# A change to a kernel

A Trainium2 kernel in raw Bass. Each change is traced through the code before it is run; then its result is given, and at the end why.

## The inputs

From the reference program:

~~~python
D_MODEL = 1024
BATCH = 1
SEQ = 256
DEPTH = 2
GRID_W = 64
CTX_LEN = 256
N_Q_HEADS = 8
N_KV_HEADS = 2
GQA_GROUP = N_Q_HEADS // N_KV_HEADS
HEAD_DIM = 64
WINDOW = 128
ATT_BLOCK = 128
ROPE_BASE = 10000.0
Q_DIM = N_Q_HEADS * HEAD_DIM
KV_DIM = N_KV_HEADS * HEAD_DIM
SG_GROUPS = 8
SG_HEAD = 64
SG_WIDTH = SG_GROUPS * SG_HEAD
SG_CHUNK = 128
EVEN_IN = Q_DIM + 2 * KV_DIM + 2 * SG_WIDTH
EVEN_MIX = Q_DIM + SG_WIDTH
CONV_WIDTH = D_MODEL
CONV_K = 3
N_GROUPS = 4
EXPERTS_PER_GROUP = 8
N_EXPERTS = N_GROUPS * EXPERTS_PER_GROUP
TOP_K_IN_GROUP = 2
EXPERT_HIDDEN = D_MODEL // 2
MOE_BLOCK = 128
N_EVEN = (DEPTH + 1) // 2
N_ODD = DEPTH // 2
EPS = 1e-6
NEG_INF = -1e30
FNET_GROUPS = 4
FNET_GROUP_DIM = 128
FNET_WIDTH = FNET_GROUPS * FNET_GROUP_DIM
NA_HEADS = 8
NA_HEAD_DIM = 64
NA_WIDTH = NA_HEADS * NA_HEAD_DIM
NA_KH = 8
NA_KW = 16
NA_SCALE = NA_HEAD_DIM ** -0.5
MLA_HEADS = 8
MLA_Q_LORA = 256
MLA_KV_LORA = 128
MLA_NOPE_DIM = 64
MLA_ROPE_DIM = 32
MLA_V_DIM = 64
def setup_inputs(seed=0):
    out = dict(first_inputs(seed))
    for name, value in second_inputs(seed + 1).items():
        if name != "x":
            out[name + "_2"] = value
    return out
def setup_inputs(seed=0):
    import zlib
    import numpy as np
    out = dict(_drawn_inputs(seed))
    spreads = {}
    factors = {'attn_sink': 8.0,
     'b_router_group': 8.0,
     'b_router_expert': 6.199,
     'c_ctx_2': 3.522,
     'ln_in_g_2': 2.775,
     'b_mod_2': 3.321,
     'mla_q_norm_g_2': 8.0,
     'mla_kv_norm_g_2': 8.0,
     'w_qr_2': 5.008,
     'na_rpb_2': 8.0}
    for name, (base, spread) in spreads.items():
        noise = np.random.default_rng([zlib.crc32(name.encode()), seed]).standard_normal(out[name].shape)
        drawn = base * np.exp(spread * noise) if base else spread * noise
        out[name] = jnp.asarray(drawn.astype(out[name].dtype))
    for name, factor in factors.items():
        out[name] = (out[name] * factor).astype(out[name].dtype)
    return out
~~~

## The kernel

This version passes the check below. Parts that the changes do not touch are left out, as marked.

~~~python
import math
from contextlib import ExitStack
import concourse.bass as bass
import numpy as np
from concourse import mybir
F32 = mybir.dt.float32
I32 = mybir.dt.int32
U32 = mybir.dt.uint32
ALU = mybir.AluOpType
ACT = mybir.ActivationFunctionType
AXX = mybir.AxisListType.X
P = 128
D = 1024
KD = D // P
T = 256
TB = T // P
HEADS = 8
NMOD = 6 * KD
EXPERTS, GROUPS = 32, 4
# ... lines 20 to 27 left out
EPS1, EPS2 = 1e-6, 1e-5
# ... lines 29 to 34 left out
HOT, HOT_C, COLD_C = 4, 64, 32
OVER_ORDER = (0, 3, 1, 4, 2, 5)
UNITS = HOT // 2 + (EXPERTS - HOT) // 4
# ... lines 38 to 44 left out
for _x in MERGES[:-2] + [("B", 8), ("G", 8)]:
# ... lines 46 to 56 left out
FIRST = {}
_at = 0
for _name, _n in STAGES:
# ... lines 60 to 93 left out
CONTEXT_STEPS = {
    "in_a": 1, "in_b": 1, "in_c": 1, "in_d": 1, "in_e": 1, "d0": 1, "a1": 3, "b1": 7, "c1": 3, "d1": 3,
    "a2": 1, "b2": 2, "c2": 2, "d2": 2, "a3": 1, "b3": 1, "c3": 1, "d3": 2, "a4": 5, "b4": 2, "c4": 6, "d4": 4,
    "a5": 5, "b5": 4, "c5": 4, "d5": 4, "a6": 2, "b6": 2, "c6": 2, "d6": 2, "a7": 2, "b7": 2, "c7": 2, "d7": 2, "a8": 2, "b8": 2,
    "c8": 2, "d8": 3, "n1_1b": 1, "a9": 2, "b9": 2, "c9": 2, "d9": 1,
# ... lines 99 to 105 stand in the diff
def lin_order():
    one = lambda name, who, a=0: [(name, a + j, w) for j, w in enumerate(who)]
    out = one("even_q", "DDDD") + one("even_k", "D") + one("even_v", "D") + one("even_rope", "DDDDD")
    out += one("even_u", "AAAA") + one("even_z", "AA") + one("even_gate", "DD") + one("even_out", "D" * KD)
    out += one("route0", "D") + one("turn0", "AAAA") + one("rank0", "D") + one("rows0", "DD")
# ... lines 111 to 128 left out
NORMS = ["n1_0", "n2_0", "n1_1", "n2_1", "final", "ln_in",
         "cq0", "ckv0", "ln1_0", "ln2_0", "cq1", "ckv1", "ln1_1", "ln2_1"]
SHIFTED = ("ln1_0", "ln2_0", "ln1_1", "ln2_1")
# ... lines 132 to 142 stand in the diff
    if _n[:2] in ("n1", "n2") or _n == "ln2_1":
        _o += KD
ATT, _u = {}, 0
for _n, _q in [(n, 2) for n in ("even", "na0", "mla0", "na1", "mla1")]:
    ATT[_n] = (_q, _u)
    _u += _q * HEADS
PAIR_HEADS = (0, 1, 4, 5)
def side_order():
    out = []
    out += [(("mean", "in"), "D"), (("var", "in"), "A")]
    run = lambda name, who: [((name, j), w) for j, w in enumerate(who)]
# ... lines 154 to 166 left out
    for i in range(3 * KD):
        out += [(("gate", i), "A"), (("branch", i), "D")]
# ... lines 169 to 183 stand in the diff
    else:
        _bank = 4 + _plain % 2
        _plain += 1
    SBEFORE.append(max((g for g, b in enumerate(SBANK) if b == _bank), default=None))
    SBANK.append(_bank)
QTILES, QRING = 8, 4
QUARTERS = []
for _stage, _tiles in (("l0_na", 128), ("l0_low", 32), ("l0_up", 28), ("l0_merge", 0), ("l0_out", 64)):
    _q = [(places(_stage, "E")[t // TILES], t % TILES // QTILES) for t in range(0, _tiles, QTILES)]
    QUARTERS += [_q[i] for i in (3, 0, 2, 1)] if _stage == "l0_up" else _q
    if _stage == "l0_merge":
# ... lines 195 to 197 left out
        QUARTERS += [_u(u) for c in range(9) for u in (UNIT_AT["G", c], UNIT_AT["B", c], UNIT_AT["G", c] + 1)]
FFN_QUARTER = len(QUARTERS)
# ... lines 200 to 206 stand in the diff
        return i // 3, i % 3
    c, r = divmod(i - PLAIN, 2)
# ... lines 209 to 235 left out
def build_program(nc, stream, par, tab_a, tab_b, wsp_d, xt, ctx2t, out):
    with ExitStack() as ctx:
        def sb(name, shape, dt=F32):
            return ctx.enter_context(nc.sbuf_tensor(name, shape, dt))
        def sem(name):
            return ctx.enter_context(nc.semaphore(name))
        ring = sb("ring", [P, RING, STRIP])
        X = sb("X", [P, KD, 2 * T])
        A = sb("A", [P, KD, 2 * T])
        par_sb = sb("par_sb", [P, N_PAR])
        tab_sb = sb("tab_sb", [P, max(N_TA, N_TC)])
        MOD = sb("MOD", [P, 4, NMOD, 2])
        MODP = sb("MODP", [P, 2, NMOD, 2])
        GSC = sb("GSC", [P, 5, KD])
# ... lines 250 to 256 stand in the diff
        SM = sb("SM", [P, 2, HEADS])
        ES = sb("ES", [P, 2, HEADS])
        BN = sb("BN", [P, TB, 10])
        FLAG = sb("FLAG", [P, 2], I32)
        ORDI = sb("ORDI", [P, 2, EXPERTS], I32)
        SMX, SNM, SSM = sb("SMX", [P, 2]), sb("SNM", [P, 2, 2]), sb("SSM", [P, 2, 2])
        work = sb("work", [P, 17152])
        spill = nc.dram_tensor("spill", (P, 2 * 5120), F32, kind="Internal").ap()
        bank = [ctx.enter_context(nc.psum_tensor(f"bank{i}", [P, 512], F32)) for i in range(8)]
        def par_(name, a=0, n=None):
            o, full = PAR[name]
            return par_sb[:, o + a:o + (full if n is None else a + n)]
# ... lines 269 to 277 left out
        def wk(at, *shape):
            return cut(work[:, at:at + int(np.prod(shape))], shape)
        def tk(at, *shape):
            return cut(tab_sb[:, at:at + int(np.prod(shape))], shape)
        ident, ones, before = par_("ident"), par_("ones"), par_("before")
        SQ, MEAN, RSTD, RSTD2 = wk(15360, 2, 512), wk(16128, T), wk(16896, T), wk(14336, 2 * T)
# ... lines 284 to 306 left out
        MK = wk(0, KD, 512)
        YB = [wk(6144 + 2048 * b, 4, 512) for b in range(3)]
# ... lines 309 to 314 stand in the diff
        GATE, UP, PARTS, PSUM2 = wk(11264, 4, P), wk(11776, 4, P), tk(1280, 6, P), tk(2048, P)
        pieces = lambda at: wk(at, 2, T)
# ... lines 317 to 335 left out
        cNQ, cNK, cV = wk(S0, 4, T), wk(S0 + 1024, 4, T), wk(S0 + 2048, TB, 512)
        cPT = wk(S0 + 3072, 4, P)
        cLOW, cLSQ, cV2, cPT2 = wk(S0, 4, T), wk(S0 + 1024, 3, T), wk(S0 + 1024, TB, 512), wk(S0 + 2048, 4, P)
# ... lines 339 to 342 left out
        cX, cA = X[:, :, T:2 * T], A[:, :, T:2 * T]
        par_in, x_in, taba_in, tabb_in, wsp_in = (sem(n) for n in ("par_in", "x_in", "taba_in", "tabb_in", "wsp_in"))
        ctx2_in, out_sent = sem("ctx2_in"), sem("out_sent")
        strip_in = [[sem(f"strip{h}_in{i}") for i in range(RING)] for h in "ab"]
        strip_used = sem("strip_used")
        silc_ready, eps_ready = sem("silc_ready"), sem("eps_ready")
        lin_ready = sem("lin_ready")
# ... lines 350 to 356 stand in the diff
        wsum_ready, wsum_used, wsum_last = sem("wsum_ready"), sem("wsum_used"), sem("wsum_last")
        ffn_scalar, ffn_vector = sem("ffn_scalar"), sem("ffn_vector")
        at_s, at_nm, at_p, at_t, at_ptc = (sem(n) for n in ("at_s", "at_nm", "at_p", "at_t", "at_ptc"))
        at_pn, at_pv, at_y, at_es = (sem(n) for n in ("at_pn", "at_pv", "at_y", "at_es"))
        z_var, z_std, z_norm, sg_ready = (sem(n) for n in ("z_var", "z_std", "z_norm", "sg_ready"))
        rt_exp_in, rt_exp, rt_mask = (sem(n) for n in ("rt_exp_in", "rt_exp", "rt_mask"))
        route_made = sem("route_made")
        cv_ready, a_ready, kr_copied, rope_done = (sem(n) for n in ("cv_ready", "a_ready", "kr_copied", "rope_done"))
        ranks_moved = [sem(f"o{l}_ranks_moved") for l in range(2)]
        dve_own = sem("dve_own")
        xg_ready, ge_ready, spt_ready, gath_ready = (sem(n) for n in ("xg_ready", "ge_ready", "spt_ready", "gath_ready"))
        gate_ready, up_ready, sil_ready, hid_ready = (sem(n) for n in ("gate_ready", "up_ready", "sil_ready", "hid_ready"))
        htr_ready, he_ready, y_ready, y_copied = (sem(n) for n in ("htr_ready", "he_ready", "y_ready", "y_copied"))
        comb_ready, res_added = sem("comb_ready"), sem("res_added")
# ... lines 371 to 376 left out
        c_lin = sem("c_lin")
        c_taken = {"D": sem("c_taken_by_vector"), "A": sem("c_taken_by_scalar")}
        c_xsum, c_centered, c_sq, c_sqsum = (sem(n) for n in ("c_xsum", "c_centered", "c_sq", "c_sqsum"))
        c_normed, c_a_ready, c_x_done = sem("c_normed"), sem("c_a_ready"), sem("c_x_done")
        c_nm, c_pn, c_kr = sem("c_nm"), sem("c_pn"), sem("c_kr")
        c_tab_in, c_spilled, c_back = sem("c_tab_in"), sem("c_spilled"), sem("c_back")
# ... lines 383 to 396 left out
        def wait_ctx(eng, *key):
            g = SGROUP[key]
            eng.wait_ge(c_taken[STAKER[g]], STAKEN[g])
# ... lines 400 to 448 left out
        def _(sp):
# ... lines 450 to 453 left out
            for l in range(2):
                for _, n, _, done in units():
                    for m in range(3):
                        base = FIRST[f"moe{l}"] + 3 * done + m * n
# ... lines 458 to 521 left out
        def _(pool):
# ... lines 523 to 535 left out
            for l in range(2):
                saved = spill[:, 5120 * l:5120 * l + 5120]
# ... lines 538 to 552 left out
        def _(pe):
# ... lines 554 to 568 left out
            def mm(o, w, x, start, stop, tells=False, place=None):
                return pay(pe.matmul(o, w, x, start=start, stop=stop, tile_position=place), tells)
            def turn(o, x, tells=False):
# ... lines 572 to 596 left out
            def context():
                quarter, freed = {}, {"l1_na": 8, "l1_low": 2, "l1_up": 2}
                def ctile(stage, n, width=1):
                    m = QUARTER[places(stage, "E")[n // TILES], n % TILES // QTILES]
                    if m not in quarter:
                        pe.wait_ge(c_in[m % QRING], 16 * (m // QRING + 1))
                        quarter[m] = cring[:, m % QRING, :]
                    at = n % QTILES
                    return quarter[m][:, at * P:(at + width) * P]
# ... lines 606 to 616 left out
                def free(stage, tiles):
                    n = tiles // QTILES - freed.get(stage, 0)
                    owed.extend([(c_used, 1)] * n)
                    freed[stage] = tiles // QTILES
                def cgroup(*key):
                    g = SGROUP[key]
                    h = SBEFORE[g]
                    if h is not None:
                        pe.wait_ge(c_taken[STAKER[h]], STAKEN[h])
                    return bank[SBANK[g]]
                def clinear(key, n, lhs, rhs, K, after=None, rows=P):
                    b = cgroup(*key)
                    for k in range(K):
                        m = mm(b[0:rows, 0:n], lhs(k), rhs(k), k == 0, k == K - 1, tells=k == K - 1)
                        if after:
                            after(k)
                    m.then_inc(c_lin, 1)
# ... lines 634 to 645 left out
                for blk in range(TB):
                    clinear(("f", blk), 512, lambda k: cA[:, k, blk * P:(blk + 1) * P], lambda k: ctile("l0_na", 4 * k, 4), KD,
                            after=(lambda k: free("l0_na", 4 * k + 4)) if blk else None)
# ... lines 649 to 665 left out
                for blk in range(TB):
                    clinear(("nv", blk), 512, lambda k: cA[:, k, blk * P:(blk + 1) * P], lambda k: ctile("l0_na", 96 + 4 * k, 4), KD,
                            after=(lambda k: free("l0_na", 96 + 4 * k + 4)) if blk else None)
# ... lines 669 to 757 left out
                for j in range(KD):
# ... lines 759 to 766 left out
                    m.then_inc(c_lin, 1)
                    yield
                yield from norm_sums("ln2")
                pe.wait_ge(c_a_ready, 4 * KD)
                for j in range(4):
# ... lines 772 to 788 stand in the diff
                    for e in range(2):
                        m = mm(b[:, e * T:(e + 1) * T], ctile("l1_up", 16 + 2 * i + e), cLOW[:, 2, :], True, True, tells=e == 1)
                    m.then_inc(c_lin, 1)
                    if i % 2:
                        free("l1_up", 16 + 4 * (i // 2) + 4)
                        yield
                for blk in range(TB):
                    clinear(("mv1", blk), 512, lambda k: cLOW[:, 2, blk * P:(blk + 1) * P], lambda k: ctile("l1_up", 24, 4), 1)
# ... lines 797 to 800 left out
            def beside(slot):
                side(thread, slot)
# ... lines 803 to 822 left out
            def seven(l, stage, q, x, i, last, rows, sums, late=None):
# ... lines 824 to 838 left out
                for p in order:
# ... lines 840 to 846 left out
                    for t in range(n):
# ... lines 848 to 850 left out
                            m.then_inc(wsum_used, 1)
                        if end:
# ... lines 853 to 884 stand in the diff
            def pair_stats(name, l):
                i = SHIFTED.index(name)
                at = lambda c: slice(c * HALF, (c + 1) * HALF)
                total = lambda b, x, c, end: mm(bank[b][:, at(c)], ones, x, False, end, tells=end and c == 0)
# ... lines 889 to 892 left out
                wait_taken(pe, f"down{l}", 7)
                total(6, X[:, KD - 1, at(0)], 0, True).then_inc(sum_ready, 1)
# ... lines 895 to 1024 left out
            def unit(l, u):
# ... lines 1026 to 1078 left out
                if U:
                    pe.wait_ge(res_added, 4 * U)
                if u + 1 < UNITS:
                    pe.wait_ge(xg_ready, U + 2)
# ... lines 1083 to 1088 stand in the diff
            def over_pass(q, p, first, came, used_sem):
                def combine(i, product):
                    pe.wait_ge(q["spt_ready"], i + (17 * p + 1))
                    for r in range(4):
                        pe.wait_ge(q["res_added"], i * 4 + (70 * p + r + 1))
# ... lines 1094 to 1218 left out
                    used()
            norm("n2_1", T)
# ... lines 1221 to 1230 stand in the diff
                w = kw = T
                modulated = lambda n: lambda k: pe.wait_ge(a_ready, KD * (2 * l + n) + k + 1)
# ... lines 1233 to 1362 left out
        def _(act):
# ... lines 1364 to 1369 left out
            def context():
                def ctake(*key):
                    g = SGROUP[key]
                    act.wait_ge(c_lin, g + 1)
                    return bank[SBANK[g]][:, :]
                def steps(n):
                    for _ in range(n):
                        yield
                flat = lambda v: v.rearrange("p a b -> p (a b)")
                def norm(name):
                    i = LNS[name]
                    yield
                    yield
                    act.wait_ge(c_centered, i + 1)
                    act.activation(SUMS[name][4], cX, ACT.Square).then_inc(c_sq, 1)
                    yield
                    act.activation(SUMS[name][3], ctake("var", name)[:, 0:T], ACT.Sqrt, bias=EPS[:, 1:2], scale=1.0 / D)\
                       .then_inc(c_taken["A"], 1)
                    yield
                    act.wait_ge(c_normed, (1, 3, 4)[i])
                    for k in range(KD):
                        act.activation(cA[:, k, :], cX[:, k, :], ACT.Identity, bias=FB[:, k, 1:2], scale=FG[:, k, 1:2])\
                           .then_inc(c_a_ready, 1)
                    yield
# ... lines 1394 to 1410 left out
                def attend(name, n, scale, pt):
                    u0 = UNIT0[name]
                    for t in range(n + 3):
                        if t < n:
                            act.wait_ge(c_nm, u0 + t + 1)
                            b = ctake("s", name, t)
                            for e in range(2):
                                m = act.activation(cPR[t % 3][:, e, :], b[:, e * T:(e + 1) * T], ACT.Exp, bias=SNM[:, t % 2, e:e + 1],
                                                   scale=scale, accum_out=SSM[:, t % 2, e:e + 1])
# ... lines 1420 to 1462 left out
                for j in range(KF):
                    if j >= 2:
                        wait_ctx(act, "ffu", j - 2)
                    act.activation(cSB[:, j % 2, :], ctake("ffg", j)[:, 0:T], ACT.Silu).then_inc(c_taken["A"], 1)
                    yield
                    yield
                yield from steps(2 * KD)
                yield from norm("ln2")
                saved = spill[:, 5120:2 * 5120]
# ... lines 1472 to 1489 stand in the diff
                                   ctake("mk1", i)[0:64, :].rearrange("p (a b) -> p a b", b=T), ACT.Copy).then_inc(c_taken["A"], 1)
                    if i == 3:
                        wait_ctx(act, "mk1", 3)
                        act.wait_ge(c_kr, 3)
                        act.dma_start(saved[0:MLA_ROWS, 3072:5120].rearrange("p (a b) -> p a b", b=T), cA[0:MLA_ROWS, :, :])\
                            .then_inc(c_spilled, 16)
                    if i % 2:
                        yield
                yield from steps(1)
                wait_ctx(act, "mv1", 1)
                act.dma_start(saved[:, 2048:3072].rearrange("p (a b) -> p a b", b=512), cV3).then_inc(c_spilled, 16)
                yield
            thread = context()
# ... lines 1503 to 1509 stand in the diff
                        come(k)
                    if mean:
                        act.wait_ge(xc_ready, NXC[name] + k + 1)
                    if base + k >= 2:
                        act.wait_ge(sq_used, base + k - 1)
                    act.activation(SQ[:, (base + k) % 2, 0:w], x(k), ACT.Square).then_inc(sq_ready, 1)
                act.wait_ge(sq_used, base + NCHUNK[name])
                act.activation(RSTD if w == T else RSTD2, bank[6][:, 0:w], ACT.Sqrt, bias=EPS[:, eps:eps + 1], scale=1.0 / dim)\
                   .then_inc(std_ready, 1)
            def shifts(name, out_, halves):
                for k in range(KD):
                    act.wait_ge(mid_ready, NMID[name] + k + 1)
# ... lines 1522 to 1524 left out
            def norm(name, w, shift, come=None, slot=None):
                squares(name, w, lambda k: X[:, k, 0:w], come=come)
                if slot:
                    beside(slot)
                shifts(name, lambda k: A[:, k, 0:w], [(0, w, shift)])
# ... lines 1530 to 1580 left out
            def attention(name, scale, PR, PT, sink=False):
# ... lines 1582 to 1589 left out
                for t in range(nb * HEADS + 4):
                    if t % 2:
                        turned(t - 2)
                    if t < nb * HEADS:
# ... lines 1594 to 1598 left out
                        act.activation(PR[:, g % 3, :], score_bank(name, g)[:, :], ACT.Exp, bias=NM[:, pb, h:h + 1],
                                       scale=scale, accum_out=SM[:, pb, h:h + 1]).then_inc(at_p, 1)
# ... lines 1601 to 1692 left out
            norm("n1_1", T, lambda k: mod(1, 0, k, 0), come=lambda k: act.wait_ge(res_added, 4 * (UNITS - 1) + k // 2 + 1),
                 slot="n1_1b")
            for j in range(3 * KD):
                c = j // 3
                if j % 3 < 2:
                    if c >= 2 and j % 3 == 0:
                        act.wait_ge(cv_ready, c - 1)
                    act.activation((BG, CG)[j % 3][:, c % 2, :], take("odd_in", j, T), ACT.Copy).then_inc(taken["A"], 1)
                if j % 4 == 3:
# ... lines 1702 to 1709 stand in the diff
            assert next(thread, None) is None
            for l in range(2):
                w = kw = T
                for j in range(4):
                    act.activation(FU[:, j, :], take(f"dft{l}", j, T), ACT.Copy).then_inc(taken["A"], 1)
                last_taken(act, f"idft{l}")
                for j in range(4):
                    act.activation(NK[:, j, 0:kw], take(f"nk{l}", j, kw), ACT.Copy).then_inc(taken["A"], 1)
                for j in range(kw // P):
                    act.activation(V2[:, j, :], take(f"nv{l}", j, 512), ACT.Copy).then_inc(taken["A"], 1)
# ... lines 1720 to 1755 left out
        def _(dve):
            own = [0]
            def link(ins):
                own[0] += 1
                ins.then_inc(dve_own, 1)
                dve.wait_ge(dve_own, own[0])
# ... lines 1762 to 1773 left out
            def context():
                def ctake(*key):
                    g = SGROUP[key]
                    dve.wait_ge(c_lin, g + 1)
                    return bank[SBANK[g]][:, :]
                def steps(n):
                    for _ in range(n):
                        yield
# ... lines 1782 to 1784 left out
                def norm(name, g, b, shift, scale, l=0):
                    i = LNS[name]
                    xs, sqs, mu, rstd, sq = SUMS[name]
                    dve.reduce_sum(xs, by_k(cX), AXX).then_inc(c_xsum, 1)
                    yield
                    dve.tensor_scalar(mu, ctake("mean", name)[:, 0:T], 1.0 / D, None, ALU.mult).then_inc(c_taken["D"], 1)
                    wait_ctx(dve, "mean", name)
                    dve.tensor_tensor(cX, cX, over_k(mu), ALU.subtract).then_inc(c_centered, 1)
                    yield
                    dve.wait_ge(c_sq, (1, 4, 5)[i])
                    dve.reduce_sum(sqs, by_k(sq), AXX).then_inc(c_sqsum, 1)
                    yield
                    wait_ctx(dve, "var", name)
                    link(dve.reciprocal(rstd, rstd))
                    one = MODP[:, l, scale:scale + KD, 1]
                    dve.tensor_tensor(FG[:, :, 1], one, par_(*g), ALU.mult)
                    link(dve.tensor_tensor(FB[:, :, 1], one, par_(*b), ALU.mult))
                    link(dve.tensor_tensor(FB[:, :, 1], FB[:, :, 1], MOD[:, 2 + l, shift:shift + KD, 1], ALU.add))
                    dve.tensor_tensor(cX, cX, over_k(rstd), ALU.mult).then_inc(c_normed, 1)
                    yield
                    dve.wait_ge(c_normed, (1, 3, 4)[i])
                    for k in range(0 if l else KD):
                        dve.wait_ge(c_a_ready, (0, 2 * KD)[i] + k + 1)
                        dve.tensor_scalar(cX[:, k, :], cX[:, k, :], par_(g[0], g[1] + k, 1), par_(b[0], b[1] + k, 1),
                                          ALU.mult, ALU.add).then_inc(c_x_done, 1)
                    x_done_at[0] += 0 if l else KD
                    dve.wait_ge(c_x_done, x_done_at[0])
                    yield
# ... lines 1813 to 1871 left out
                rot = slice(64, 96)
# ... lines 1873 to 1889 left out
                        dve.tensor_tensor(cMG[:, o, :], s, p, ALU.mult).then_inc(c_taken["D"], 1)
# ... lines 1891 to 1893 left out
                        dve.tensor_tensor(cMG[:, o, :], cMG[:, o, :], cRT[:, b % 2, :], ALU.add).then_inc(c_taken["D"], 1)
                    yield
                def outer(stage, gate, pause):
                    for j in range(KD):
# ... lines 1898 to 1900 left out
                        dve.scalar_tensor_tensor(cX[:, j, :], cX[:, j, :], ALPHA, cRT[:, j % 2, :], ALU.mult, ALU.add)\
                           .then_inc(c_taken["D"], 1)
# ... lines 1903 to 1906 left out
                yield from norm("ln1", ("ln1_g", 0, KD), ("ln1_b", 0, KD), 24, 32)
                for j in range(KF):
                    yield
                    wait_ctx(dve, "ffg", j)
                    dve.tensor_tensor(cHB(j), cSB[:, j % 2, :], ctake("ffu", j)[:, 0:T], ALU.mult).then_inc(c_taken["D"], 1)
# ... lines 1912 to 1928 stand in the diff
                    yield
            thread = context()
            def beside(slot):
                side(thread, slot)
            def root(name, w):
                dve.wait_ge(std_ready, NSTAT[name] + 1)
# ... lines 1935 to 1937 left out
            def norm(name, w, x, out_, halves):
                r = root(name, w)
                for k in range(NCHUNK[name]):
                    for lo, hi, s in halves:
# ... lines 1942 to 1952 stand in the diff
                dve.tensor_tensor(FG[:, :, 0], one, par_(*g), ALU.mult)
                link(dve.tensor_tensor(FB[:, :, 0], one, par_(*b), ALU.mult))
                link(dve.tensor_tensor(FB[:, :, 0], FB[:, :, 0], MOD[:, 2 + l, shift:shift + KD, 0], ALU.add))
            def spread(name, scaled):
                i = SHIFTED.index(name)
                dve.wait_ge(sum_ready, 3 * i + 3)
                link(dve.tensor_scalar(MEAN[:, 0:T], bank[6][:, 0:T], 1.0 / D, None, ALU.mult))
                link(dve.tensor_tensor(DEV2, MEAN[:, 0:T], bank[6][:, 0:T], ALU.mult))
                dve.wait_ge(sum_ready, 3 * i + 4)
                dve.tensor_tensor(RSTD, bank[5][:, 0:T], DEV2, ALU.subtract).then_inc(var_ready, 1)
                def even(k):
                    dve.tensor_tensor(X[:, k, 0:T], X[:, k, 0:T], MEAN[:, 0:T], ALU.subtract).then_inc(xc_ready, 1)
# ... lines 1965 to 1967 left out
                for k in range(KD):
                    if k + 2 < KD:
                        even(k + 2)
                    dve.wait_ge(xc_ready, KD + (SHIFT_BY + KD) * i + SHIFT_BY + k + 1)
                    scaled(k).then_inc(mid_ready, 1)
            def layer_norm(name, g, b, l, shift, scale):
# ... lines 1974 to 1980 stand in the diff
                    for k in range(KD):
                        dve.tensor_tensor(X[:, k, 0:T], X[:, k, 0:T], RSTD[:, 0:T], ALU.mult).then_inc(mid_ready, 1)
# ... lines 1983 to 1985 left out
            def scale_x(k, g, b):
                dve.wait_ge(a_ready, done_x[0] + k + 1)
                dve.tensor_scalar(X[:, k, 0:T], X[:, k, 0:T], par_(g[0], g[1] + k, 1), par_(b[0], b[1] + k, 1),
                                  ALU.mult, ALU.add).then_inc(x_done, 1)
# ... lines 1990 to 2006 stand in the diff
                    if t < nb * HEADS:
                        g, b, h = u0 + t, t // HEADS, t % HEADS
# ... lines 2009 to 2083 left out
                dve.tensor_tensor(C[:, 3, :], part[:, 2, :], low[:, 2, :], ALU.add).then_inc(taken["D"], 1)
# ... lines 2085 to 2088 left out
                dve.tensor_tensor(C[:, 0:3, :], part, high[:, 0:3, :], ALU.add).then_inc(taken["D"], 1)
# ... lines 2090 to 2102 left out
                return dve.scalar_tensor_tensor(GSC[:, slot, :], MOD[:, which, first:first + KD, s], 1.0, g, ALU.add, ALU.mult)
            def residual(stage, j, n, gate):
                dve.scalar_tensor_tensor(X[:, j, 0:n], take(stage, j, n), gate, X[:, j, 0:n], ALU.mult, ALU.add)\
# ... lines 2106 to 2112 stand in the diff
            take_mods(0, 0, 0, 0, 4)
            gain(0, 0, 8, 0, par_("g1", 0, KD))
            link(gain(1, 0, 8, 1, par_("g1", 0, KD)))
            norm("n1_0", 2 * T, lambda k: X[:, k, :], lambda k: A[:, k, :],
# ... lines 2117 to 2237 left out
            def moe(l):
# ... lines 2239 to 2292 left out
                dve.tensor_copy(MS, r[:, 64:96]).then_inc(taken["D"], 1)
# ... lines 2294 to 2337 left out
                    dve.tensor_copy(ROWS[:, 2 * j:2 * j + 2, :].rearrange("p a b -> p (a b)"), b[:, :]).then_inc(taken["D"], 1)
                wait_taken(dve, f"rows{l}", 1)
# ... lines 2340 to 2345 stand in the diff
                    unit(l, u, g2)
                dve.wait_ge(res_added, 4 * UNITS * (l + 1))
# ... lines 2348 to 2394 left out
            gain(4, 1, 32, 0, par_("g2", KD, KD))
            for j in range(KD):
                residual("odd_out", j, T, MOD[:, 1, 16 + j, 0:1])
# ... lines 2398 to 2408 stand in the diff
            def modulate(l, shift, scale, w):
                for k in range(KD):
                    for s in range(w // T):
                        m = dve.tensor_scalar(A[:, k, s * T:(s + 1) * T], X[:, k, s * T:(s + 1) * T],
                                              MODP[:, l, scale + k, s:s + 1], MOD[:, 2 + l, shift + k, s:s + 1],
                                              ALU.mult, ALU.add)
                    m.then_inc(a_again, 1)
# ... lines 2416 to 2501 left out
                        dve.scalar_tensor_tensor(X[:, j, 0:T], p, g, X[:, j, 0:T], ALU.mult, ALU.add).then_inc(taken["D"], 1)
# ... lines 2503 to 2518 left out
            for l in range(2):
                w = kw = T
                for j in range(TB):
                    dve.tensor_copy(FT[:, j, :], take(f"f{l}", j, 512)).then_inc(taken["D"], 1)
# ... lines 2523 to 2531 left out
                    dve.tensor_scalar(NQ[:, j, 0:w], take(f"nq{l}", j, w), 0.125, None, ALU.mult).then_inc(taken["D"], 1)
# ... lines 2533 to 2539 left out
                    dve.tensor_copy(LOW[:, j, 0:n], take(f"low{l}", j, n)).then_inc(taken["D"], 1)
# ... lines 2541 to 2545 left out
                rot, far = slice(64, 96), slice(96, 128)
# ... lines 2547 to 2560 left out
                    dve.tensor_copy(V2[:, j, :], take(f"mv{l}", j, 512)).then_inc(taken["D"], 1)
# ... lines 2562 to 2569 left out
                            dve.tensor_tensor(MG[:, o, 0:w], s, take(f"merge{l}", j + 1, w), ALU.mult).then_inc(taken["D"], 1)
# ... lines 2571 to 2620 left out
def _fm(w):
    K, N = w.shape
    return w.reshape(K // P, P, N // P, P).transpose(2, 0, 1, 3).reshape(-1, P, P)
def _tm(w):
    K, N = w.shape
# ... lines 2626 to 2779 left out
~~~

## The check

Each version is built for the chip and then run in the instruction-level simulator with its race detector on. The run must end, and the outputs must be finite and agree with the reference within bounds. A version can fail by a data race, a semaphore race, a deadlock, NaN or inf, wrong values, a read of memory that it has not written, or a refusal by the build. The simulator fills memory that was never written with NaN and refuses most reads of bytes that still belong to an earlier tile. The race detector takes semaphore waits and drains, with what follows from them, as order. Queue order serves between TensorE's matmuls and transposes, except in the row-tile case below; on another engine it does not order a compute instruction's write after an earlier compute instruction's read, whatever the distance. It also counts as data races, when nothing orders them, two engines on one PSUM bank and 32-partition quadrant, reads included; two matmuls from different row tiles of one tiling mode into one bank and quadrant; and two Pool instructions in which different Q7 cores both read or both write the same 16 partitions, the cores being counted from each operand's start partition. A wait on an engine's compute instruction covers its earlier compute instructions. Most reads of SBUF or PSUM bytes last written under another tensor's name are refused, padding included.

## Change 1, to the kernel above

~~~diff
--- before.py
+++ after.py
@@ -99,7 +99,7 @@
     "a10": 1, "b10": 2, "c10": 2, "d10": 4, "a11": 4, "b11": 1, "c11": 2, "d11": 4, "a12": 1, "b12": 1,
     "d12": 1, "a13": 4, "b13": 2, "c13": 2, "d13": 4, "a14": 4, "b14": 2, "c14": 2, "d14": 4, "a15": 3,
     "b15": 1, "c15": 2, "d15": 3, "a16": 3, "b16": 1, "c16": 2, "d16": 2, "a17": 2, "b17": 2, "c17": 2,
-    "d17": 1, "final_b": 3, "final_c": 5,
+    "d17": 5, "final_b": 1, "final_c": 9,
 }
 HALF = T // 2
 EARLY = 2
@@ -132,11 +132,12 @@
 SHIFT_BY = 4
 NCHUNK = {n: 2 if n[:2] == "cq" else 1 if n[:3] == "ckv" else KD for n in NORMS}
 NBASE, NMEAN, NSTAT, NOUT, NMID, NXC = {}, {}, {}, {}, {}, {}
-_b = _m = _o = _d = _x = 0
-for _i, _n in enumerate(NORMS):
-    NBASE[_n], NSTAT[_n], NMEAN[_n], NOUT[_n], NMID[_n], NXC[_n] = _b, _i, _m, _o, _d, _x
+_b = _m = _o = _d = _x = _s = 0
+for _n in NORMS:
+    NBASE[_n], NSTAT[_n], NMEAN[_n], NOUT[_n], NMID[_n], NXC[_n] = _b, _s, _m, _o, _d, _x
     _b += 0 if _n in SHIFTED else NCHUNK[_n]
-    _d += NCHUNK[_n]
+    _d += 0 if _n == "final" else NCHUNK[_n]
+    _s += _n != "final"
     if _n == "ln_in":
         _m += 1
         _x += KD
@@ -169,15 +170,16 @@
     out += run("out", "D" * KD) + [(("mean", "ln1"), "D"), (("var", "ln1"), "A")]
     for j in range(KF):
         out += [(("ffg", j), "A"), (("ffu", j), "D")]
-    return out + run("down", "D" * KD) + [(("mean", "ln2"), "D"), (("var", "ln2"), "A")] + run("nk1", "AAAA") + run("nv1", "AA") \
-        + run("low1", "DD") + [(("var", "ckv1"), "A")] + run("mk1", "AAAA") + run("mv1", "DD")
+    return out + run("down", "D" * KD) + [(("mean", "ln2"), "D"), (("var", "ln2"), "A")] + run("nk1", "AAAA") + run("low1", "DD") \
+        + [(("var", "ckv1"), "A")] + run("nv1", "AA") \
+        + run("mk1", "AAAA") + run("mv1", "DD")
 SGROUP, STAKER, STAKEN, SBANK, SBEFORE = {}, [], [], [], []
 _plain = 0
 for _key, _w in side_order():
     SGROUP[_key] = len(STAKER)
     STAKER.append(_w)
     STAKEN.append(STAKER.count(_w))
-    if _key[0] == "turn":
+    if _key[0] == "turn" or _key == ("var", "ckv1"):
         _bank = 7
     elif _key[0] in ("s", "pv"):
         _bank = 4 + _key[2] % 2
@@ -200,7 +202,7 @@
 _blocks = [(2 * p + kind, row) for p in range(PAIR) for row in range(2) for kind in range(2)]
 _blocks += [(UPS + 3 * g + i, row) for g in range(KD // 2) for row in range(2) for i in range(3)]
 QUARTERS += [(places("l0_ffn", "E")[b // 2], 2 * (b % 2) + row) for b, row in _blocks]
-for _stage, _tiles in (("l1_na", range(64, 128, QTILES)), ("l1_low", (16, 24)), ("l1_up", (16, 24))):
+for _stage, _tiles in (("l1_na", range(64, 96, QTILES)), ("l1_low", (16, 24)), ("l1_na", range(96, 128, QTILES)), ("l1_up", (16, 24))):
     QUARTERS += [(places(_stage, "E")[t // TILES], t % TILES // QTILES) for t in _tiles]
 def merge_step(i):
     if i < PLAIN:
@@ -250,7 +252,7 @@
         SILC = sb("SILC", [P, 2, KD, 58])
         FG = sb("FG", [P, KD, 2])
         FB = sb("FB", [P, KD, 2])
-        EPS = sb("EPS", [P, 2])
+        EPS = sb("EPS", [P, 3])
         OPEN = sb("OPEN", [P, 1])
         MX = sb("MX", [P, 2, HEADS])
         NM = sb("NM", [P, 2, HEADS])
@@ -309,6 +311,7 @@
         LOW = YB[2]
         PR2, PT2 = wk(12288, 3, 512), wk(14336, 2, 512)
         XSUM = wk(15616, T)
+        GAINS = lambda k: tk(1280 + P * k, P) if k < KD - 1 else wk(15616, P)
         MG, SG = wk(0, KD, T), wk(14336, 2, 512)
         GATED, BRANCH = [wk(at, 4, P) for at in (5120, 5632)], [wk(at, 4, P) for at in (15360, 15872)]
         HB, HBT = wk(0, KF, T), wk(5632, PAIR, 4, P)
@@ -350,7 +353,7 @@
         taken = {"D": sem("taken_by_vector"), "A": sem("taken_by_scalar")}
         sum_ready, xc_ready, sq_ready, sq_used = (sem(n) for n in ("sum_ready", "xc_ready", "sq_ready", "sq_used"))
         mid_ready, norm_out, std_ready = (sem(n) for n in ("mid_ready", "norm_out", "std_ready"))
-        xsum_step, xsum_ready, x_done, a_again = (sem(n) for n in ("xsum_step", "xsum_ready", "x_done", "a_again"))
+        xsum_ready, x_done, a_again = (sem(n) for n in ("xsum_ready", "x_done", "a_again"))
         square_made, square_added, var_ready = sem("square_made"), sem("square_added"), sem("var_ready")
         mod_taken, silc_zero, mod_done = sem("mod_taken"), sem("silc_zero"), sem("mod_done")
         mod_raw, mod_copied = sem("mod_raw"), sem("mod_copied")
@@ -772,17 +775,23 @@
                     clinear(("nk1", j), T, lambda k: ctile("l1_na", 64 + j * KD + k), lambda k: cA[:, k, :], KD)
                     free("l1_na", 64 + (j + 1) * KD)
                     yield
-                for blk in range(TB):
-                    clinear(("nv1", blk), 512, lambda k: cA[:, k, blk * P:(blk + 1) * P], lambda k: ctile("l1_na", 96 + 4 * k, 4), KD,
-                            after=(lambda k: free("l1_na", 96 + 4 * k + 4)) if blk else None)
-                    yield
                 for j in range(2):
                     clinear(("low1", j), T, lambda k: ctile("l1_low", (2 + j) * KD + k), lambda k: cA[:, k, :], KD)
                     free("l1_low", (3 + j) * KD)
                     yield
-                pe.wait_ge(c_sq, 6)
-                mm(cgroup("var", "ckv1")[:, 0:T], ones, cLOW[:, 0, :], True, True, tells=True).then_inc(c_lin, 1)
-                yield
+                b = [cgroup("nv1", blk) for blk in range(TB)]
+                for k in range(KD):
+                    for blk in range(TB):
+                        m = mm(b[blk][:, :], cA[:, k, blk * P:(blk + 1) * P], ctile("l1_na", 96 + 4 * k, 4), k == 0, k == KD - 1,
+                               tells=k == KD - 1)
+                        if k == KD - 1:
+                            m.then_inc(c_lin, 1)
+                    free("l1_na", 96 + 4 * k + 4)
+                    yield
+                    if k == 0:
+                        pe.wait_ge(c_sq, 6)
+                        mm(cgroup("var", "ckv1")[:, 0:T], ones, cLOW[:, 0, :], True, True, tells=True).then_inc(c_lin, 1)
+                        yield
                 pe.wait_ge(c_normed, 5)
                 for i in range(4):
                     b = cgroup("mk1", i)
@@ -853,32 +862,42 @@
                             m.then_inc(lin_ready, 1)
                 if x >= MB and x % 2:
                     used()
-            def norm(name, w, mean=False):
+            def norm(name, w):
                 K, base = NCHUNK[name], NBASE[name]
-                if mean:
-                    pe.wait_ge(xsum_ready, NMEAN[name] + 1)
-                    mm(bank[6][:, 0:w], ones, XSUM[:, 0:w], True, True, tells=True).then_inc(sum_ready, 1)
                 for k in range(K):
                     pe.wait_ge(sq_ready, base + k + 1)
                     mm(bank[6][:, 0:w], ones, SQ[:, (base + k) % 2, 0:w], k == 0, k == K - 1, tells=True).then_inc(sq_used, 1)
+            def final_sums():
+                base = NBASE["final"]
+                def square(k):
+                    pe.wait_ge(sq_ready, base + k + 1)
+                    mm(bank[6][:, 0:T], ones, SQ[:, (base + k) % 2, 0:T], k == 0, False, tells=True).then_inc(sq_used, 1)
+                for k in range(KD):
+                    pe.wait_ge(res_added, 4 * (2 * UNITS - 1) + k // 2 + 1)
+                    m = mm(bank[1][:, 0:T], GAINS(k), X[:, k, 0:T], k == 0, k == KD - 1, tells=k == KD - 1)
+                    if k == KD - 1:
+                        m.then_inc(sum_ready, 1)
+                    if k:
+                        square(k - 1)
+                square(KD - 1)
             def stats(name, j, K):
                 i = SHIFTED.index(name)
                 def at(k):
                     if j == SHIFT_BY and k == K // 2:
-                        pe.wait_ge(xsum_ready, 2 * i + 2)
+                        pe.wait_ge(xsum_ready, 2 * i + 1)
                         mm(bank[6][:, 0:T], ones, XSUM, True, True, tells=True).then_inc(sum_ready, 1)
                     if j == KD - 1 and k == K - 2:
-                        pe.wait_ge(xsum_ready, 2 * i + 3)
+                        pe.wait_ge(xsum_ready, 2 * i + 2)
                         mm(bank[6][:, 0:T], ones, XSUM, True, False)
                         pe.wait_ge(square_added, (KD - 1) * (i + 1))
                         mm(bank[5][:, 0:T], ones, SQSUM, True, False)
                 return at
             def shift_sums(name):
-                pe.wait_ge(xsum_ready, 2 * SHIFTED.index(name) + 2)
+                pe.wait_ge(xsum_ready, 2 * SHIFTED.index(name) + 1)
                 mm(bank[6][:, 0:T], ones, XSUM, True, True, tells=True).then_inc(sum_ready, 1)
             def most_sums(name):
                 i = SHIFTED.index(name)
-                pe.wait_ge(xsum_ready, 2 * i + 3)
+                pe.wait_ge(xsum_ready, 2 * i + 2)
                 mm(bank[6][:, 0:T], ones, XSUM, True, False)
                 pe.wait_ge(square_added, (KD - 1) * (i + 1))
                 mm(bank[5][:, 0:T], ones, SQSUM, True, False)
@@ -1083,6 +1102,8 @@
                 for r in range(4):
                     if r == 3 and u + 1 < UNITS:
                         pe.wait_ge(res_added, 4 * U + 1)
+                    if r == 3 and U + 1 == 2 * UNITS:
+                        wait_ctx(pe, "var", "ckv1")
                     for h in range(2):
                         m = mm(comb_bank(u, r)[:, h * T:(h + 1) * T], YP(2 * r + h), SPT[:, :], True, True, tells=h == 1)
                     m.then_inc(comb_ready, 1)
@@ -1221,10 +1242,12 @@
             wait_ctx(pe, "out", 3)
             route_mods(1, 0, 2)
             moe(1)
-            norm("final", T)
+            final_sums()
             beside("final_b")
-            pe.wait_ge(mid_ready, NMID["final"] + KD)
-            norm("ln_in", T, mean=True)
+            base = NBASE["ln_in"]
+            for k in range(KD):
+                pe.wait_ge(sq_ready, base + k + 1)
+                mm(bank[6][:, 0:T], ones, SQ[:, (base + k) % 2, 0:T], False, k == KD - 1, tells=True).then_inc(sq_used, 1)
             beside("final_c")
             assert next(thread, None) is None
             for l in range(2):
@@ -1472,18 +1495,19 @@
                 for j in range(4):
                     act.activation(cNK[:, j, :], ctake("nk1", j)[:, 0:T], ACT.Copy).then_inc(c_taken["A"], 1)
                     yield
-                for blk in range(TB):
-                    act.activation(cV[:, blk, :], ctake("nv1", blk), ACT.Copy).then_inc(c_taken["A"], 1)
-                    if blk == 1:
-                        wait_ctx(act, "nv1", 1)
-                        act.dma_start(saved[:, 0:1024].rearrange("p (a b) -> p a b", b=T), cNK).then_inc(c_spilled, 16)
-                        act.dma_start(saved[:, 1024:2048].rearrange("p (a b) -> p a b", b=512), cV).then_inc(c_spilled, 16)
-                    yield
                 yield from steps(2)
                 wait_ctx(act, "low1", 0)
                 act.activation(cLOW[:, 0, :], cLOW[:, 2, :], ACT.Square).then_inc(c_sq, 1)
+                yield
                 act.activation(cMEAN, ctake("var", "ckv1")[:, 0:T], ACT.Sqrt, bias=EPS[:, 1:2], scale=1.0 / P)\
                    .then_inc(c_taken["A"], 1)
+                yield
+                yield from steps(KD - 2)
+                for blk in range(TB):
+                    act.activation(cV[:, blk, :], ctake("nv1", blk), ACT.Copy).then_inc(c_taken["A"], 1)
+                wait_ctx(act, "nv1", 1)
+                act.dma_start(saved[:, 0:1024].rearrange("p (a b) -> p a b", b=T), cNK).then_inc(c_spilled, 16)
+                act.dma_start(saved[:, 1024:2048].rearrange("p (a b) -> p a b", b=512), cV).then_inc(c_spilled, 16)
                 yield
                 for i in range(4):
                     act.activation(cA[0:64, 2 * i:2 * i + 2, :],
@@ -1503,7 +1527,7 @@
             def beside(slot):
                 side(thread, slot)
             def squares(name, w, x, mean=False, come=None):
-                base, dim, eps = NBASE[name], NCHUNK[name] * P, 0 if name[:2] in ("n1", "n2", "fi") else 1
+                base, dim, eps = NBASE[name], NCHUNK[name] * P, 0 if name[:2] in ("n1", "n2") else 2 if mean else 1
                 act.activation(OPEN[:, :], EPS[:, 0:1], ACT.Sqrt)
                 for k in range(NCHUNK[name]):
                     if come:
@@ -1702,8 +1726,13 @@
                     beside(f"odd{j}")
             norm("n2_1", T, lambda k: mod(1, 24, k, 0), come=lambda k: wait_taken(act, "odd_out", k))
             moe(1)
-            squares("final", T, lambda k: X[:, k, 0:T],
-                    come=lambda k: act.wait_ge(res_added, 4 * (2 * UNITS - 1) + k // 2 + 1))
+            base = NBASE["final"]
+            act.activation(OPEN[:, :], EPS[:, 0:1], ACT.Sqrt)
+            for k in range(KD):
+                act.wait_ge(res_added, 4 * (2 * UNITS - 1) + k // 2 + 1)
+                if base + k >= 2:
+                    act.wait_ge(sq_used, base + k - 1)
+                act.activation(SQ[:, (base + k) % 2, 0:T], X[:, k, 0:T], ACT.Square, scale=EPS2 ** 0.5).then_inc(sq_ready, 1)
             beside("final_b")
             layer_norm("ln_in", T)
             beside("final_c")
@@ -1912,17 +1941,20 @@
                     yield
                 yield from outer("down", 40, True)
                 yield from norm("ln2", ("ln2_g", 0, KD), ("ln2_b", 0, KD), 0, 8, 1)
-                yield from steps(4 + TB)
+                yield from steps(4)
                 for j in range(2):
                     dve.tensor_copy(cLOW[:, 2 + j, :], ctake("low1", j)[:, 0:T]).then_inc(c_taken["D"], 1)
                     yield
-                wait_ctx(dve, "low1", 1)
-                dve.tensor_copy(cA[rot, :, :], cLOW[rot, 3:4, :].broadcast_to([32, KD, T])).then_inc(c_kr, 1)
+                yield
                 wait_ctx(dve, "var", "ckv1")
                 link(dve.reciprocal(cMEAN, cMEAN))
                 dve.scalar_tensor_tensor(cLOW[:, 2, :], cLOW[:, 2, :], par_("gkv", 1, 1), cMEAN, ALU.mult, ALU.mult)\
                    .then_inc(c_normed, 1)
                 yield
+                yield from steps(KD - 1)
+                ctake("nv1", 1)
+                wait_ctx(dve, "low1", 1)
+                dve.tensor_copy(cA[rot, :, :], cLOW[rot, 3:4, :].broadcast_to([32, KD, T])).then_inc(c_kr, 1)
                 yield from steps(2)
                 for blk in range(TB):
                     dve.tensor_copy(cV3[:, blk, :], ctake("mv1", blk)).then_inc(c_taken["D"], 1)
@@ -1942,11 +1974,13 @@
                         m = dve.scalar_tensor_tensor(out_(k)[:, lo:hi], x(k)[:, lo:hi], s(k), r[:, lo:hi],
                                                      ALU.mult, ALU.mult)
                     m.then_inc(mid_ready, 1)
-            def center(name, w):
+            def center(name):
                 dve.wait_ge(sum_ready, NMEAN[name] + 1)
-                link(dve.tensor_scalar(MEAN[:, 0:w], bank[6][:, 0:w], 1.0 / D, None, ALU.mult))
                 for k in range(KD):
-                    dve.tensor_tensor(X[:, k, 0:w], X[:, k, 0:w], MEAN[:, 0:w], ALU.subtract).then_inc(xc_ready, 1)
+                    dve.wait_ge(sq_ready, NBASE["final"] + k + 1)
+                    dve.scalar_tensor_tensor(X[:, k, 0:T], X[:, k, 0:T], par_("gf", k, 1), bank[1][:, 0:T], ALU.mult, ALU.subtract)\
+                       .then_inc(xc_ready, 1)
+                beside("final_b")
             done_x = [0]
             def fold(g, b, l, shift, scale):
                 one = MODP[:, l, scale:scale + KD, 0]
@@ -1974,7 +2008,7 @@
                 if name in SHIFTED:
                     spread(name, lambda k: dve.tensor_tensor(X[:, k, 0:T], X[:, k, 0:T], RSTD[:, 0:T], ALU.mult))
                 else:
-                    center(name, T)
+                    center(name)
                     fold(g, b, l, shift, scale)
                     dve.wait_ge(xc_ready, NXC[name] + KD)
                     root(name, T)
@@ -1990,17 +2024,6 @@
             def scaled_x():
                 done_x[0] += KD
                 dve.wait_ge(x_done, done_x[0])
-            summed = [0]
-            def sum_up(k, w):
-                if k:
-                    if k > 1:
-                        dve.wait_ge(xsum_step, summed[0])
-                    m = dve.tensor_tensor(XSUM[:, 0:w], X[:, 0, 0:w] if k == 1 else XSUM[:, 0:w], X[:, k, 0:w], ALU.add)
-                    if k == KD - 1:
-                        m.then_inc(xsum_ready, 1)
-                    else:
-                        m.then_inc(xsum_step, 1)
-                        summed[0] += 1
             def attention(name, scale, PR, y, sink=False, bias=None):
                 nb, u0 = ATT[name]
                 for t in range(nb * HEADS + 5):
@@ -2106,7 +2129,8 @@
                    .then_inc(taken["D"], 1)
             dve.memset(SILC[:, :, :, :], 0.0).then_inc(silc_zero, 1)
             dve.memset(EPS[:, 0:1], EPS1)
-            dve.memset(EPS[:, 1:2], EPS2).then_inc(eps_ready, 1)
+            dve.memset(EPS[:, 1:2], EPS2)
+            dve.memset(EPS[:, 2:3], EPS1 * EPS2).then_inc(eps_ready, 1)
             dve.wait_ge(par_in, 16)
             dve.wait_ge(mod_raw, 1)
             mod_copy(0)
@@ -2340,6 +2364,8 @@
                 if l:
                     take_mods(2, 28, 6, 0, 5)
                     plus_one(0, 3 * KD, NMOD)
+                    for k in range(KD):
+                        dve.tensor_scalar(GAINS(k), ones, par_("gf", k, 1), 1.0 / D, ALU.mult, ALU.mult)
                 else:
                     take_mods(1, 16, 4, 0, 5)
                 for u in range(UNITS):
@@ -2398,11 +2424,6 @@
             last_taken(dve, "odd_out")
             norm("n2_1", T, lambda k: X[:, k, 0:T], lambda k: A[:, k, 0:T], [(0, T, lambda k: GSC[:, 4, k:k + 1])])
             moe(1)
-            norm("final", T, lambda k: X[:, k, 0:T], lambda k: X[:, k, 0:T], [(0, T, lambda k: par_("gf", k, 1))])
-            for k in range(KD):
-                dve.wait_ge(mid_ready, NMID["final"] + k + 1)
-                sum_up(k, T)
-            beside("final_b")
             layer_norm("ln_in", ("lni_g", 0, KD), ("lni_b", 0, KD), 0, 0, 8)
             beside("final_c")
             assert next(thread, None) is None
~~~

### Trace

1. Inventory, in diff order.
- CONTEXT_STEPS: d17 1→5, final_b 3→1, final_c 5→9.
- Norm counters: "final" leaves NMID and NSTAT.
- Side order: low1, then ckv1, then nv1; ckv1 moves to bank 7.
- QUARTERS: reordered the same way.
- EPS gains a third column.
- GAINS: tab_sb 1280..2176 and work 15616..15744.
- xsum_step is dropped; xsum_ready waits drop by one.
- PE context: nv1 is interleaved over k and blk.
- PE main: `final_sums` uses banks 1 and 6, and the ln_in squares continue bank 6.
- The last unit's combine waits for ckv1.
- ACT: context reordered, eps choice changed, scaled final squares.
- DVE: context reordered, new `center`, sum_up removed, EPS memset and GAINS writes added.

2. Is the algebra right? The old path was f = g·x/sqrt(m2+EPS1), then a layer norm of f with EPS2. With y = g·x − mean(g·x), the result is y/sqrt(var(y) + EPS2·(m2+EPS1)). `scale=EPS2 ** 0.5` in the Square gives EPS2·x². Bank 6 sums this with y², ACT scales by 1/D, and the bias is column 2 = EPS1·EPS2. GAINS(k) holds gf/D in every column, so `mm(bank[1][:, 0:T], GAINS(k), X...)` gives mean(g·x) on all partitions. DVE computes X·gf − bank1. The values agree.

3. Bank 6 accumulation. `square(0)` has start True and squares 1..7 have start False. The ln_in squares have start False, with stop at k=7. Only final_b runs between them. Its PE step writes nv1 in banks 4 and 5, and `_bank` never gives 6. A start clears only its own bank's bits, so the partial sum survives.

4. sq counters. Final takes indices base..base+7 and ln_in takes base+8..base+15, because `_b` still adds 8 for final. ACT waits `sq_used` ≥ base+k−1 before reusing a slot. At k=0 of ln_in this is final's square 6, which PE reaches without needing ln_in. PE issues mean k=7 with the sum_ready increment, then squares 6 and 7. DVE's center needs sum_ready 1 and sq_ready. There is no cycle.

5. Can center overwrite X[k] while it is still read? PE's mean reads end before sum_ready. ACT's Square of X[k] is covered by `dve.wait_ge(sq_ready, NBASE["final"] + k + 1)`. DVE's own residual writes are covered by the moe wait `res_added, 4 * UNITS * (l + 1)`. The operands are X in SBUF, a pointer scalar, and one PSUM tensor, which is legal.

6. Counters after the removals. sum_ready still gets exactly one increment before the shifted norms, so 3i+3 and 3i+4 hold. xsum_ready loses its ln_in increment, and the printed waits become 2i+1 and 2i+2. NSTAT for ln_in is 4, and four std_ready increments precede it (n1_0, n2_0, n1_1, n2_1), so waiting for 5 is right. ln_in's mid_ready base loses 8 along with the 8 dropped increments. Lines 889–892 of pair_stats are left out; what is printed of it only completes bank 6 from X.

7. EPS column 2: its memset now carries eps_ready and follows the other two, so ACT's wait covers all three. The column is chosen by `2 if mean else 1`; cq and ckv do not use a mean and keep column 1. The line that passes mean for ln_in is left out, but the existing xc_ready wait depends on it.

8. GAINS: `tk(1280 + P*k, P)` for k=0..6 covers 1280..2176, exactly PARTS plus PSUM2. GAINS(7) lies at 15616..15744. SQ slot 0 at width T ends at 15616, and slot 1 begins at 15872, so the T-wide squares miss it. DVE writes all eight at the start of moe(1). PE first reads after res_added 4·17+1, a later DVE instruction, so they have landed. XSUM reuses 15616 only after center has waited for sum_ready. Whether anything else in moe(1), cHB for instance, uses those bytes is left out. Counting context steps back from the end (15 + 4 + about 6 + 16 + 44) puts moe(1) near the context's FFN.

9. Context steps after nk1.
- PE: low1 (1, 2), nv1 k=0 (3), var (4), k=1..7 (5–11), mk1 (12, 13), mv1 (14, 15).
- ACT: steps 1, 2; Square 3; Sqrt 4; six idle 5–10; nv1 copies 11; mk1 12, 13; idle 14; spill 15.
- DVE: low1 1, 2; idle 3; normed 4; idle 5–11; kr 12; idle 13; mv1 14, 15.

The total 5+1+9 = 15 agrees on each engine. No engine waits in a step for something issued in a later one: PE step 3 needs the low1 takes of steps 1–2, PE 4 needs ACT 3, and ACT 4 needs PE 4.

10. c_lin order. PE increments low1 0, low1 1, var ckv1, nv1 0, nv1 1, because nv1 k=0 increments nothing. This equals side_order. ACT takes ckv1 and then nv1, which matches STAKEN. The nv1 groups are consecutive plain groups, so they get different banks, and cgroup waits for each low1 take.

11. Quarters. nk1 frees l1_na up to 12. low1 frees 3 and then 4. nv1 frees at k=1, 3, 5, 7, giving 13..16. QUARTERS lists na 64..96, low 16 and 24, na 96..128, then up, the order of consumption. The ring of four never needs more than one nv1 quarter at once.

12. cA hazards. The kr copy writes cA[64:96] while nv1 reads cA. `ctake("nv1", 1)` waits for the k=7 increment before the copy. ACT's mk1 writes follow mk1's c_lin, which comes after nv1. cNK, cV and cLOW are at S0+1024, S0+2048 and S0, so they are disjoint. The two spill DMAs follow a wait for both nv1 takes and keep their issue order on c_spilled. Moving ckv1 ahead of cV therefore disturbs no buffer seen.

13. Bank 7: var ckv1 is written in d17. The last combine at r=3 waits with `wait_ctx(pe, "var", "ckv1")`, which fits comb_bank(last, 3) being bank 7. The take is in ACT's own d17. Slot placement is in lines 1026–1078, left out, and earlier main readers of bank 7 are left out too. Slots of 4 steps such as d14 already cross engines the same way.

14. Bank 1: the first mean matmul waits only for res_added r=0, so bank 1 must not be a pending combine bank of r=1..3. comb_bank is left out and nothing printed contradicts the choice. After center, the next PE stages wait on a_ready, which follows all of DVE's bank 1 reads.

15. Forecast: every printed count, order and formula closes. The riskiest new access is the write of bank 1 after `pe.wait_ge(res_added, 4 * (2 * UNITS - 1) + k // 2 + 1)`. That wait closes it if bank 1 belongs to r=0 or to no combine. The bank 7 use, closed by `wait_ctx(pe, "var", "ckv1")`, comes next. If the forecast is wrong, a data race on bank 1, bank 7 or the GAINS bytes is likeliest. A pass is expected.

Verdict before the run: it passes the check (chance of passing: 73 in 100).

### Result

The version passed the check. It also gave the right result on a Trainium2 chip.

## Why change 1 passed

A near version failed with a data race:

~~~text
PsumBankConflict: PSUM bank conflict (core 0): Activation READ(bank7) and the earlier PE WRITE(bank7) both use PSUM bank 7, partitions 0-31, and nothing orders them: the earlier instruction is PE instruction #4375 and engine Activation is only synchronized with PE instructions through #4365.
Prior Instruction I-10226 :  PE Matmult out=[dt.float32@bank7_set+256:[[512, 128], [1, 256]]] in=[dt.float32@work_set+3328:[[17152, 128], [1, 256]], dt.float32@A_set+3712:[[4096, 128], [1, 128]]] start_tensor_calc=True stop_tensor_calc=True tile_size=(128, 128) tile_position=(0, 0)  update:S[comb_ready]++1
[cut]
~~~

From that version to this one:

~~~diff
--- before.py
+++ after.py
@@ -1103,4 +1103,6 @@
                     if r == 3 and u + 1 < UNITS:
                         pe.wait_ge(res_added, 4 * U + 1)
+                    if r == 3 and U + 1 == 2 * UNITS:
+                        wait_ctx(pe, "var", "ckv1")
                     for h in range(2):
                         m = mm(comb_bank(u, r)[:, h * T:(h + 1) * T], YP(2 * r + h), SPT[:, :], True, True, tells=h == 1)
~~~

This version gives `("var", "ckv1")` bank 7 and moves it into `d17`. In that slot PE writes its sums, and ACT's Sqrt reads them into `cMEAN` after waiting only on `c_lin`. The last unit's combine at r=3 also writes bank 7. Without a wait, PE can go on to that matmul while ACT still reads.

The near version lacks only the two added lines. Its message shows "Activation READ(bank7)" against a PE matmul into `bank7_set+256` that increments `comb_ready`. ACT was ordered only after PE instructions through #4365, while the matmul is #4375. The ACT instruction is not printed; it is likely the ckv1 Sqrt. The two touch different columns, 0 to 255 against 256 to 511. The PSUM page counts a conflict per bank and 32-partition quadrant, whichever columns are touched, and says the hardware raises `PSUM_COLLISION` for such a pair when the accesses overlap.

`wait_ctx(pe, "var", "ckv1")` holds PE until ACT's `c_taken` increment, which rides on the read itself. It cannot deadlock: the Sqrt needs ckv1's `c_lin`, issued in PE's context step 4, and `d17` now has 5 steps on each engine. That the combine follows PE's `d17` is likely; the `beside` call is left out.

The trace in hindsight. The forecast was right. Step 13 decided it, naming bank 7 and the wait that protects it, though it inferred `comb_bank` from left-out lines; the near message confirms that a combine writes bank 7.

Step 8 is false where it says DVE writes GAINS "at the start of moe(1)": the writes come after the `rows1` copies, just before the unit loop. Its "about 6" for the ln2 norm is also false: ACT and DVE each yield 5 times. Its 44 rests on `KF`, not printed.

Steps 7, 8, 13 and 14 rested partly on left-out lines. The pass settles for the simulator the doubts on bank 1, the GAINS bytes and earlier bank 7 readers; the chip run shows only a right result.

To carry over. When a side group moves to another PSUM bank or a later slot, list the main thread's next writes to that bank and check that each waits for the group's reader. Disjoint columns of one bank and quadrant do not help.
